# A change to a kernel

A Trainium2 kernel in raw Bass for eight cores. Each change is traced through the code before it is run; then its result is given, and at the end why.

## The inputs

From the reference program:

~~~python
D_MODEL = 1024
BATCH = 1
SEQ = 1024
DEPTH = 1
DEC_BATCH = 8
DEC_SEQ = 1
PAST_LEN = 2048
PAGE_SIZE = 128
SSM_EXPAND = 2
D_INNER = SSM_EXPAND * D_MODEL
SSM_HEAD_DIM = 64
SSM_HEADS = D_INNER // SSM_HEAD_DIM
SSM_GROUPS = 4
SSM_HPG = SSM_HEADS // SSM_GROUPS
D_STATE = 128
CONV_W = 4
CONV_DIM = D_INNER + 2 * SSM_GROUPS * D_STATE
SSD_CHUNK = 128
SB_HEAD_DIM = 64
SB_HEADS = D_MODEL // SB_HEAD_DIM
SB_KV_HEADS = 4
SB_REP = SB_HEADS // SB_KV_HEADS
SB_Q_BLOCK = 128
SB_SCALE = SB_HEAD_DIM ** -0.5
SB_BIAS_INIT = -7.0
D_FF = 4 * D_MODEL
DEEPNORM_ALPHA = (2.0 * DEPTH) ** 0.25
DEEPNORM_BETA = (8.0 * DEPTH) ** -0.25
LN_EPS = 1e-5
RMS_EPS = 1e-5
IN_SIZES = (D_INNER, CONV_DIM, SSM_HEADS, SB_HEADS * SB_HEAD_DIM,
            SB_KV_HEADS * SB_HEAD_DIM, SB_KV_HEADS * SB_HEAD_DIM, 2 * D_MODEL)
IN_DIM = sum(IN_SIZES)
IN_SPLITS = tuple(int(s) for s in np.cumsum(IN_SIZES)[:-1])
kernel_name = "hybrid_ssd_stickbreak_deepnorm_step"
~~~

The reference program's inputs, by name, type and shape, before any split over the cores:

~~~text
x_prompt: float32 [1, 1024, 1024]
x_sample: float32 [8, 1, 1024]
cache_k: float32 [1, 160, 128, 4, 64]
cache_v: float32 [1, 160, 128, 4, 64]
state_ssm: float32 [1, 8, 32, 64, 128]
state_conv: float32 [1, 8, 3, 3072]
page_table: int32 [8, 16]
w_in: float32 [1, 1024, 8736]
conv_w: float32 [1, 4, 3072]
conv_b: float32 [1, 3072]
dt_bias: float32 [1, 32]
a_log: float32 [1, 32]
d_skip: float32 [1, 32]
ssm_norm_w: float32 [1, 2048]
w_ssm_br: float32 [1, 2048, 1024]
w_attn_br: float32 [1, 1024, 1024]
sb_logit_bias: float32 [1, 16]
w_out: float32 [1, 1024, 1024]
ln1_g: float32 [1, 1024]
ln1_b: float32 [1, 1024]
w_up: float32 [1, 1024, 4096]
w_down: float32 [1, 4096, 1024]
ln2_g: float32 [1, 1024]
ln2_b: float32 [1, 1024]
~~~

## The kernel

This version passes the check below. Parts that the changes do not touch are left out, as marked.

~~~python
from contextlib import ExitStack
import numpy as np
import concourse.bass as bass
from concourse import mybir
F32 = mybir.dt.float32
F32R = mybir.dt.float32r
I32 = mybir.dt.int32
ACT = mybir.ActivationFunctionType
ALU = mybir.AluOpType
AX_X = mybir.AxisListType.X
NCORES = 8
D = 1024
SEQ = 1024
NDEC = 8
KT = D // 128
OWN = SEQ // NCORES
OWN0 = SEQ - OWN
NT = SEQ + 2
W = OWN + 1
NCH = SEQ // 128
HALF = NCH // 2
D_INNER = 2048
XT = D_INNER // 128
HEADS = 32
GROUPS = 4
CONV_DIM = D_INNER + 2 * GROUPS * 128
CT = CONV_DIM // 128
# ... lines 28 to 39 left out
NPIECE = NT // 3
PIECES = [(n * NPIECE, (n + 1) * NPIECE) for n in range(3)]
RAWLEN = 3 + SEQ + 4
ACCLEN = RAWLEN - 3
CW = 4 + W
RAWC = 3 + OWN + 4
ACCC = RAWC - 3
NTAIL = 7
U_DT = 0
U_B = U_DT + 1
U_Q = U_B + GROUPS
U_K = U_Q + KT
U_V = U_K + 2
U_C = U_V + 2
U_SLOT = U_C + GROUPS
U_GATE = U_SLOT + 2 * XT
# ... lines 56 to 58 left out
U_UP = U_OUT + KT
U_DOWN = U_UP + UPT
N_UNIT = U_DOWN + 4 * KT
SPLIT = ([U_DT] + [U_B + n for n in range(GROUPS)] + [U_K, U_K + 1, U_V, U_V + 1]
# ... lines 63 to 68 stand in the diff
OBANKS = 5
CENTRE = ((0, 1), (1, 2), (2, 4), (4, 6), (6, 8))
C_ID, C_TRI, C_KEEP, C_FAR, C_ONE, C_LIVE, C_ROW = 0, 128, 256, 384, 512, 640, 650
C_SEL, C_SELJ, C_LATER, C_FOLD, C_END = 651, 779, 795, 923, 939
def build(nc):
    def din(name, shape, dt=F32):
        return nc.dram_tensor(name, shape, dt, kind="ExternalInput").ap()
# ... lines 76 to 81 stand in the diff
    convp_in = din("convp", [128, CT, 8])
    headp_in = din("headp", [HEADS, 2])
    colp_in = din("colp", [128, 3 * 16 + 4 * KT])
    sbd_in = din("sbd", [128, 1])
    pages_in = din("pages", [128, PAGES], I32)
    cache_k = din("cache_k", [N_POOL * 128, 256])
    cache_v = din("cache_v", [N_POOL * 128, 256])
    h0_in = din("h0", [128, XT, 128])
    y_out = dout("y", [128, KT, W])
    kv_out = dout("kv", [128, 4, W])
    hl_out = dout("hl", [XT, 128, 128])
    tail_out = dout("tail", [128, CT, NTAIL])
    hd_out = dout("hd", [128, XT, 128])
    cum_scr = nc.dram_tensor("cum_scr", [HEADS, OWN], F32, kind="Internal").ap()
    with ExitStack() as ctx:
# ... lines 97 to 103 left out
        xh = sb("xh", [128, KT, NT], F32R)
        xl = sb("xl", [128, KT, NT], F32R)
        late = nc.alloc_sbuf_tensor_at("late", [128, 2 * KT * NT], F32, offset=x_at)
        xo = sb("xo", [128, KT, CW])
        ring = sb("ring", [128, RING, KT, 128])
# ... lines 109 to 130 left out
        raw = sb("raw", [128, RAWLEN + 1])
# ... lines 132 to 140 left out
        tail = sb("tail_sb", [128, CT, NTAIL])
        y1 = sb("y1", [128, 2, W])
        sqacc = sb("sqacc", [128, W])
        t2 = sb("t2", [128, W])
        small = sb("small", [128, 64])
        PS = ctx.enter_context(nc.psum_tensor("PS", [128, 8, 512], F32))
# ... lines 147 to 169 left out
        CE = cut(big, 1024, 2, 2, 128)
# ... lines 171 to 195 left out
        s_w = [sem(f"s_w{n}") for n in range(RING + MORE)]
        s_cst, s_convp, s_par = sem("s_cst"), sem("s_convp"), sem("s_par")
        s_own, s_xo = sem("s_own"), sem("s_xo")
        s_xh, s_xl, s_wh, s_wl = sem("s_xh"), sem("s_xl"), sem("s_wh"), sem("s_wl")
        s_ptab, s_pidx = sem("s_ptab"), sem("s_pidx")
        s_kpg, s_vpg = sem("s_kpg"), sem("s_vpg")
        s_cumw, s_out = sem("s_cumw"), sem("s_out")
        s_h0in, s_hdo = [sem(f"s_h0in{n}") for n in range(4)], [sem(f"s_hdo{n}") for n in range(4)]
        s_kh, s_kl, s_qh, s_ql = sem("s_kh"), sem("s_kl"), sem("s_qh"), sem("s_ql")
        s_cumr = [sem("s_cumr0"), sem("s_cumr1")]
        s_hlo = sem("s_hlo")
        s_unit = sem("s_unit")
        s_raw, s_conv, s_silu, s_tail = sem("s_raw"), sem("s_conv"), sem("s_silu"), sem("s_tail")
        s_rawc, s_convc, s_siluc = sem("s_rawc"), sem("s_convc"), sem("s_siluc")
        s_init = sem("s_init")
# ... lines 211 to 216 left out
        s_wdT, s_wdc, s_od, s_odc = sem("s_wdT"), sem("s_wdc"), sem("s_od"), sem("s_odc")
        s_vtr, s_vtok = sem("s_vtr"), sem("s_vtok")
        s_cb, s_cbm, s_diag, s_bc, s_bcc = sem("s_cb"), sem("s_cbm"), sem("s_diag"), sem("s_bc"), sem("s_bcc")
# ... lines 220 to 224 left out
        s_wtr, s_wtc, s_pv, s_pvc = sem("s_wtr"), sem("s_wtc"), sem("s_pv"), sem("s_pvc")
        s_xtr, s_xw, s_st, s_hl, s_hl1 = sem("s_xtr"), sem("s_xw"), sem("s_st"), sem("s_hl"), sem("s_hl1")
        s_y, s_y1, s_pd, s_ydm, s_yd, s_h = sem("s_y"), sem("s_y1"), sem("s_pd"), sem("s_ydm"), sem("s_yd"), sem("s_h")
# ... lines 228 to 235 left out
        place, loads, before = [], [], []
        for u in range(N_UNIT):
            n = (u - U_GATE) % len(s_w)
            further = u >= U_GATE and n >= RING
            at = n if further else (U_GATE + n if u >= U_GATE else u) % RING
# ... lines 241 to 244 left out
        def tile_at(u):
            return ring[:, place[u]] if place[u] < RING else more[place[u] - RING]
# ... lines 247 to 259 left out
        def _(sp):
            def load(u):
                old = before[u]
                if old in SPLIT and place[u] < RING:
                    sp.wait_ge(s_wl, SPLIT.index(old) + 1)
# ... lines 265 to 274 stand in the diff
            sp.dma_start(convp[:, :, :], convp_in).then_inc(s_convp, 16)
            load(2)
# ... lines 277 to 285 stand in the diff
                    sp.dma_start(kv_out[:, 2:4, :], vT[:, :, OWN0:OWN0 + W]).then_inc(s_out, 16)
            sp.wait_ge(s_tail, CT)
            sp.dma_start(tail_out, tail[:, :, :]).then_inc(s_out, 16)
            for lo in range(0, KT, 2):
                hi = lo + 2
                sp.wait_ge(*normed(1, hi - 2))
                sp.wait_ge(*normed(1, hi - 1))
                sp.dma_start(y_out[:, lo:hi, :], res[:, lo:hi, :]).then_inc(s_out, 16)
            sp.wait_ge(s_out, 16 * 7)
            for n in range(4):
                sp.wait_ge(s_hdo[n], 16 * (XT // 4))
            sp.wait_ge(s_hlo, 16 * XT)
        @block.tensor
        def _(pe):
            mm, tr = nc.tensor.matmul, nc.tensor.transpose
            def passes(out, place, k, hi, lo, start, stop):
                w_hi, w_lo = wh[:, place, k, :], wl[:, place, k, :]
# ... lines 303 to 319 stand in the diff
                        op.then_inc(s_unit, 1)
                    for f in between:
                        f(i)
# ... lines 323 to 325 left out
            def own_tokens(u, out, before=0):
                w = weights(u)
                for k in range(KT):
                    op = mm(out, w[:, k, :], xo[:, k, 4 - before:CW], start=(k == 0), stop=(k == KT - 1))
                op.then_inc(s_unit, 1)
            def turn_tokens(src, b0):
# ... lines 332 to 345 stand in the diff
            pe.wait_ge(s_raw, 1)
            all_tokens(U_B + 2, 3)
            turn_b(1)
            pe.wait_ge(s_raw, 2)
            all_tokens(U_B + 3, 0)
            turn_b(2)
            pe.wait_ge(s_raw, 3)
            pe.wait_ge(s_xo, 16)
# ... lines 354 to 359 left out
            def turn_dt():
# ... lines 361 to 364 left out
                tr(PS[:, 6, 256:288], dtr[:, OWN0:SEQ], ident[0:HEADS, 0:HEADS])
                tr(PS[:, 6, 288:320], dtu[:, 0:OWN], ident[0:HEADS, 0:HEADS])
                for n in range(2):
                    op = mm(PS[:, 6, 320 + 16 * n:336 + 16 * n], sel, dtl[:, 16 * n:16 * n + 16], start=True, stop=True)
                op.then_inc(s_dtT, 1)
            def key_scores(c):
                pe.wait_ge(s_kst, 4 * c + 4)
                for jb in range(4):
                    op = mm(PS[32 * jb:32 * jb + 32, 3, :], qbd[:, c, :], kst[:, jb, :], start=(c == 0), stop=(c == 1))
# ... lines 374 to 401 left out
            mm(PS[:, 7, 0:1], later, ld[:, 0:1], start=True, stop=True).then_inc(s_later, 1)
# ... lines 403 to 417 left out
            for n in range(GROUPS):
                if n == 3:
                    pe.wait_ge(s_rawc, 1)
                own_tokens(U_C + n, PS[:, n % 3, 0:CW], 4)
                if n == 0:
                    pe.wait_ge(s_odv, 1)
                    for c in range(2):
                        op = mm(PS[:, 7, 256 + 16 * c:272 + 16 * c], odv[:, 128 * c:128 * c + 128], fold, start=True, stop=True)
                    op.then_inc(s_odt, 1)
            pe.wait_ge(s_odc, 4)
            turn_tokens(vT[:, 0, :], 6).then_inc(s_vtr, 1)
            Y, PV, SIN, SOWN = (PS[:, 7, 128 * n:128 * n + 128] for n in range(4))
            def out_y(t):
                pe.wait_ge(s_M, t + 1)
                pe.wait_ge(s_CE, t + 1)
                pe.wait_ge(s_hl, t + 1)
                if t:
                    pe.wait_ge(s_y1, t)
                y = [PS[64 * h:64 * h + 64, 7, 0:128] for h in range(2)]
                for h in range(2):
                    mm(y[h], xdt[:, t % 2, 64 * h:64 * h + 64], M[:, t % 2, h, :], start=True, stop=False)
                for h in range(2):
                    op = mm(y[h], hst[:, t % 2, 64 * h:64 * h + 64], CE[:, t % 2, h, :], start=False, stop=True)
                op.then_inc(s_y, 1)
            def turn_weights(t):
                pe.wait_ge(s_we, t + 1)
                turn_tokens(zb, 5).then_inc(s_wtr, 1)
# ... lines 445 to 453 stand in the diff
                        kv = 2 * (n // 4) + k
                        op = mm(PS[64 * k:64 * k + 64, 7, 128:256], vtok[:, HALF * half + kb, 64 * kv:64 * kv + 64],
                                wts[:, 512 * k + 128 * kb:512 * k + 128 * kb + 128], start=(kb == 0), stop=(kb == HALF - 1))
                op.then_inc(s_pv, 1)
            def scores(t):
                n, half = t // 2, 1 - t % 2
                if t:
                    pe.wait_ge(s_ab, t)
                else:
                    pe.wait_ge(s_vtok, 2)
                pe.wait_ge(s_ql, n + 1)
                pe.wait_ge(s_kl, n // 4 + 1)
                keys = slice(512 * half, 512 * half + 512)
                for i, (a, b) in enumerate(((0, 0), (0, 1), (1, 0))):
                    for k in range(2):
                        rows = slice(64 * k, 64 * k + 64)
                        op = mm(PS[:, 3 + k, :], qsplit[rows, a, :], ksplit[rows, b, keys], start=(i == 0), stop=(i == 2))
                op.then_inc(s_sc, 1)
            def turn_x(t):
                pe.wait_ge(s_silu, GROUPS + t + 1)
                pe.wait_ge(s_wtc, t + 1)
                turn_tokens(xs, 5).then_inc(s_xtr, 1)
            def state(t):
                g = t // (XT // GROUPS)
                pe.wait_ge(s_xw, 2 * t + 2)
                pe.wait_ge(s_pvc, t + 1)
                for c in range(NCH):
                    op = mm(SIN if c < NCH - 1 else SOWN, btok[:, c, 128 * g:128 * g + 128], xw[:, 128 * c:128 * c + 128],
                            start=(c in (0, NCH - 1)), stop=(c >= NCH - 2))
                op.then_inc(s_st, 1)
            def slot_zero_b0():
                turn_tokens(vT[:, 1, :], 3).then_inc(s_vtr, 1)
            def slot_zero_b1():
                pe.wait_ge(s_siluc, GROUPS)
                pe.wait_ge(s_vtok, 1)
                for g in range(GROUPS):
                    op = mm(PS[:, 7, 128 * g:128 * g + 128], bown[:, g, 0:OWN], cown[:, g, 0:OWN], start=True, stop=True)
# ... lines 491 to 493 left out
                for n in range(2 * GROUPS):
                    op = mm(PS[:, 5 + n // 4, 128 * (n % 4):128 * (n % 4) + 128], ones, diag[:, n, :], start=True, stop=True)
                op.then_inc(s_bc, 1)
            for t in range(XT):
                u = U_SLOT + 2 * t
                if t == 0:
                    pe.wait_ge(s_kv, 4)
                elif t == 1:
                    pe.wait_ge(s_bcc, 1)
                else:
# ... lines 504 to 523 stand in the diff
                else:
                    pe.wait_ge(s_rawc, GROUPS)
                all_tokens(u + 1, 0, [between])
                if t:
                    state(t - 1)
            def out_units(o, us, src, ready=None):
                if o >= OBANKS:
                    pe.wait_ge(*evacuated(o - OBANKS))
                for n, u in enumerate(us):
                    w = weights(u)
                    for k in range(KT):
# ... lines 535 to 537 left out
                        op = mm(PS[:, o % OBANKS, 0:W], w[:, k, :], src[:, i, :], start=(i == 0),
                                stop=(i == KT * len(us) - 1))
                    op.then_inc(s_unit, 1)
            last = XT - 1
            for n in range(2 * KT):
                if n == 0:
                    pe.wait_ge(s_raw, GROUPS + XT)
                if n == 3:
                    pe.wait_ge(s_ab, XT)
                out_units(O_GATE + n, [U_GATE + n], xo[:, :, 4:CW])
                if n == 1:
                    out_y(last - 1)
                    pe.wait_ge(s_xw, 2 * last)
                    turn_weights(last)
                if n == 3:
                    attend(last)
                    turn_x(last)
                if n == 6:
                    state(last)
                if n == 9:
                    out_y(last)
            pe.wait_ge(s_pvc, XT)
            for n in range(KT):
                out_units(O_ATT + n, [U_ATT + n], aT)
                if n == 3:
                    pe.wait_ge(s_h, 4 * XT)
                    mm(PS[:, 6, 0:W], ones, sqacc[:, :], start=True, stop=True).then_inc(s_rms, 1)
            for n in range(KT):
                out_units(O_SSM + n, [U_SSM + 2 * n, U_SSM + 2 * n + 1], hT)
            def mean(l, o):
                pe.wait_ge(s_acc, 5 * l + 5)
                mm(PS[:, 6, 0:W], ones, racc, start=True, stop=False)
                for n in (KT - 2, KT - 1):
                    pe.wait_ge(*evacuated(o + n))
                    op = mm(PS[:, 6, 0:W], ones, res[:, n, :], start=False, stop=(n == KT - 1))
                op.then_inc(s_mean, 1)
            def variance(l):
                for c, (lo, hi) in enumerate(CENTRE):
                    pe.wait_ge(s_sqs, len(CENTRE) * l + c + 1)
                    for n in range(lo, hi):
                        op = mm(PS[:, 7, 0:W], ones, sqs[:, n, :], start=(n == 0), stop=(n == KT - 1))
# ... lines 579 to 594 left out
        def _(act):
            def fn(out, in_, f, **kw):
                return nc.scalar.activation(out, in_, f, **kw)
            def split_w(u):
                i = SPLIT.index(u)
                act.wait_ge(*loaded(u))
                if i >= SETS:
                    act.wait_ge(s_unit, SPLIT[i - SETS] + 1)
                nc.scalar.copy(wh[:, i % SETS], tile_at(u)).then_inc(s_wh, 1)
            def split_x(k):
                act.wait_ge(s_x[k], 16)
                nc.scalar.copy(xh[:, k, :], xin[k]).then_inc(s_xh, 1)
            def keep_raw(i, ct, b0):
                if i:
                    act.wait_ge(s_conv, 4 * i)
                    act.wait_ge(s_tail, i if i <= GROUPS else i + GROUPS)
                nc.scalar.copy(raw[:, 3:3 + 2 * NPIECE].rearrange("p (a b) -> p a b", a=2), PS[:, b0:b0 + 2, 0:NPIECE])
                nc.scalar.copy(raw[:, 3 + 2 * NPIECE:3 + SEQ], PS[:, b0 + 2, 0:SEQ - 2 * NPIECE])
                nc.scalar.copy(raw[:, 3 + SEQ:6 + SEQ], convp[:, ct, 5:8])
                nc.scalar.copy(raw[:, RAWLEN - 1:RAWLEN], PS[:, b0 + 2, SEQ - 2 * NPIECE:SEQ + 1 - 2 * NPIECE]).then_inc(s_raw, 1)
            def conv_silu(i, own):
                act.wait_ge(s_conv, 4 * i + 4)
                fn(own[:, 0:OWN], xs[:, OWN0:SEQ], ACT.Silu)
                fn(own[:, OWN:OWN + 1], xs[:, ACCLEN - 1:ACCLEN], ACT.Silu).then_inc(s_own, 1)
                act.wait_ge(s_own, i + 1)
                fn(xs[:, :], xs[:, :], ACT.Silu).then_inc(s_silu, 1)
            def keep_all(n, dst, b0):
                act.wait_ge(s_unit, U_K + n + 1)
                nc.scalar.copy(dst.rearrange("p (a b) -> p a b", a=3), PS[:, b0:b0 + 3, 0:NPIECE]).then_inc(s_kv, 1)
            act.wait_ge(s_w[0], 16)
# ... lines 625 to 633 stand in the diff
            split_w(U_B + 1)
            act.wait_ge(s_unit, U_B + 1)
            keep_raw(0, 16, 3)
            split_w(U_B + 2)
# ... lines 638 to 642 left out
            act.wait_ge(s_unit, U_B + 2)
            keep_raw(1, 17, 0)
            split_w(U_B + 3)
# ... lines 646 to 652 left out
            act.wait_ge(s_unit, U_B + 3)
            keep_raw(2, 18, 3)
            act.wait_ge(s_dt, 11)
            fn(dte[:, 0:OWN0], dtv[:, 1:OWN0 + 1], ACT.Exp).then_inc(s_dta, 1)
            fn(dte[:, OWN0:SEQ], dtu[:, 0:OWN], ACT.Exp, bias=dtu[:, OWN - 1:OWN], scale=-1.0).then_inc(s_dta, 1)
            fn(dtl[:, SEQ:SEQ + 1], dtl[:, SEQ:SEQ + 1], ACT.Exp).then_inc(s_dta, 1)
            conv_silu(2, bown[:, 2, :])
            act.wait_ge(s_unit, U_B + 4)
            keep_raw(3, 19, 0)
            def keep_q(n):
                act.wait_ge(s_unit, U_Q + n + 1)
                nc.scalar.copy(qT[:, n, :], PS[:, 3 + n % 3, 0:W]).then_inc(s_qev, 1)
# ... lines 665 to 672 left out
            act.wait_ge(s_cumw, 16)
# ... lines 674 to 690 left out
            for n in range(GROUPS):
                act.wait_ge(s_unit, U_C + n + 1)
                nc.scalar.copy(rawc[:, n, 0:3 + OWN], PS[:, n % 3, 1:4 + OWN])
                nc.scalar.copy(rawc[:, n, 3 + OWN:6 + OWN], convp[:, 20 + n, 5:8])
                nc.scalar.copy(rawc[:, n, RAWC - 1:RAWC], PS[:, n % 3, 4 + OWN:5 + OWN]).then_inc(s_rawc, 1)
# ... lines 696 to 703 left out
            def attention_softplus(t):
                n = t // 2
                act.wait_ge(s_sc, t + 1)
                if t == 0:
                    act.wait_ge(s_tail, 2 * GROUPS)
                    act.wait_ge(s_odc, 4)
# ... lines 710 to 723 left out
            def keep_weights(t):
# ... lines 725 to 727 left out
                nc.scalar.copy(wts, PS[:, 5:7, :].rearrange("p a b -> p (a b)")).then_inc(s_wtc, 1)
            def split_keys(c):
# ... lines 730 to 732 left out
                else:
                    act.wait_ge(s_sc, XT // 2)
                nc.scalar.copy(ksplit[:, 0, :], kT[:, c, 0:SEQ]).then_inc(s_kh, 1)
            def split_queries(n):
# ... lines 737 to 742 left out
                nc.scalar.copy(qsplit[:, 0, :], qT[:, n, 0:OWN]).then_inc(s_qh, 1)
            def store_state(t):
                act.wait_ge(s_pd, 4 * t + 4)
                act.dma_start(hd_out[:, t, :], h0[:, t % 4, :]).then_inc(s_hdo[t % 4], 16)
            def load_state(t):
# ... lines 748 to 762 stand in the diff
                fn(CE[:, t % 2], CE[:, t % 2], ACT.Exp).then_inc(s_ceexp, 1)
            def slot_silu(t):
                if t >= 2:
                    act.wait_ge(s_y1, t - 1)
                    act.wait_ge(s_yd, t - 1)
                conv_silu(GROUPS + t, xown[:, t % 2, :])
            split_keys(0)
            for t in range(XT):
                u = U_SLOT + 2 * t
                if t:
                    act.wait_ge(s_unit, u)
                    keep_raw(GROUPS + t - 1, t - 1, 0)
                act.wait_ge(s_unit, u + 1)
# ... lines 776 to 778 left out
                nc.scalar.copy(hT[:, t, :], PS[:, 5, 0:W]).then_inc(s_zg, 1)
                if t == 0:
                    split_queries(0)
                if t:
                    attention_exp(t - 1)
# ... lines 784 to 790 stand in the diff
                if t:
                    keep_weights(t - 1)
                    act.preload_act_table_set("silu_and_others")
# ... lines 794 to 798 left out
                if t % 2 and t + 1 < XT:
                    split_queries((t + 1) // 2)
                if t == XT // 2 - 1:
                    split_keys(1)
            last = XT - 1
            store_state(last - 1)
            act.wait_ge(s_unit, U_GATE)
            keep_raw(GROUPS + last, last, 0)
            attention_exp(last)
            decay_exp(last)
            def gate(n):
                act.wait_ge(s_unit, U_GATE + n + 1)
# ... lines 811 to 813 left out
            keep_weights(last)
            slot_silu(last)
# ... lines 816 to 820 left out
            def norm_tail(l):
                for c, (lo, hi) in enumerate(CENTRE):
                    act.wait_ge(s_ctr, len(CENTRE) * l + c + 1)
                    fn(sqs[:, lo:hi, :], res[:, lo:hi, :], ACT.Square).then_inc(s_sqs, 1)
# ... lines 825 to 831 left out
            for n in range(UPT):
                act.wait_ge(s_unit, U_UP + n + 1)
# ... lines 834 to 836 left out
        def _(dve):
            v = nc.vector
            tt, ts, stt, copy = v.tensor_tensor, v.tensor_scalar, v.scalar_tensor_tensor, v.tensor_copy
            def split_w(u):
                i = SPLIT.index(u)
                dve.wait_ge(s_wh, i + 1)
                tt(wl[:, i % SETS], tile_at(u), wh[:, i % SETS].bitcast(F32), ALU.subtract).then_inc(s_wl, 1)
            def split_x(k):
                dve.wait_ge(s_xh, k + 1)
                tt(xl[:, k, :], xin[k], xh[:, k, :].bitcast(F32), ALU.subtract).then_inc(s_xl, 1)
            v.memset(wh[:, 0, :, HEADS:128].bitcast(F32), 0.0).then_inc(s_init, 1)
            v.memset(wl[:, 0, :, HEADS:128].bitcast(F32), 0.0).then_inc(s_init, 1)
            v.memset(small[:, 0:1], EPS).then_inc(s_init, 1)
            v.memset(raw[:, 0:3], 0.0).then_inc(s_init, 1)
            v.memset(sqacc[:, :], 0.0).then_inc(s_init, 1)
            v.memset(qbd[:, :, :], 0.0).then_inc(s_init, 1)
            def conv(i, ct):
                dve.wait_ge(s_raw, i + 1)
                if 0 < i <= GROUPS:
# ... lines 856 to 861 stand in the diff
                    stt(xs[:, :], raw[:, k:k + ACCLEN], convp[:, ct, k:k + 1], xs[:, :], ALU.mult, ALU.add).then_inc(s_conv, 1)
            def keep_b(j):
                dve.wait_ge(s_btr, j + 1)
                copy(btok[:, :, 128 * j:128 * j + 128],
                     PS[:, 6:8, :].rearrange("p a (c n) -> p (a c) n", n=128)).then_inc(s_btok, 1)
# ... lines 867 to 875 stand in the diff
            dve.wait_ge(s_unit, U_DT + 1)
            ts(dtr.rearrange("p (a b) -> p a b", a=3), PS[0:HEADS, 0:3, 0:NPIECE], headp[:, 0:1], None, ALU.add).then_inc(s_dt, 1)
            split_w(U_B + 1)
# ... lines 879 to 882 left out
            split_w(U_B + 2)
# ... lines 884 to 890 left out
            split_w(U_B + 3)
# ... lines 892 to 899 left out
            v.memset(dtv[:, OWN0:OWN0 + 1], 0.0).then_inc(s_dt, 1)
            dve.wait_ge(s_dt, 9)
            one_b = cst[0:HEADS, C_ONE:C_ONE + 1]
            dve.wait_ge(s_cst, 16)
# ... lines 904 to 910 left out
            tt(dte[:, 0:SEQ], dte[:, 0:SEQ], dtr[:, 0:SEQ], ALU.mult).then_inc(s_dt, 1)
            ts(dtl[:, 0:16], selj, dtr[:, SEQ:SEQ + 1], None, ALU.mult).then_inc(s_dt, 1)
            ts(dtl[:, 16:32], selj, dtl[:, SEQ:SEQ + 1], None, ALU.mult).then_inc(s_dt, 1)
# ... lines 914 to 919 left out
            tt(tokw[:, :, :], PS[:, 6, 0:320].rearrange("p (c h) -> p c h", h=HEADS),
               live.rearrange("p (c o) -> p c o", o=1).to_broadcast([128, 10, HEADS]), ALU.mult).then_inc(s_tokw, 1)
            copy(dec[:, :, :].rearrange("p a b -> p (a b)"), PS[:, 6, 320:352]).then_inc(s_dec, 1)
            dve.wait_ge(s_qev, KT)
            for c in range(2):
                for k in range(2):
                    copy(qbd[64 * k:64 * k + 64, c, 8 * c + 4 * k:8 * c + 4 * k + 4],
                         qT[64 * k:64 * k + 64, 4 * c:4 * c + 4, OWN]).then_inc(s_qbd, 1)
            for i in range(8):
# ... lines 929 to 931 left out
                copy(kst[:, i % 4, :], PS[:, 6 + i % 2, :]).then_inc(s_kst, 1)
# ... lines 933 to 939 left out
            copy(small[:, 48:49], PS[:, 7, 0:1]).then_inc(s_dd, 1)
# ... lines 941 to 944 left out
            copy(wdT.rearrange("p x j h -> p (x j h)"), PS[:, 6, :]).then_inc(s_wdc, 1)
            dve.wait_ge(s_od, 1)
            copy(odv, PS[:, 7, 0:256]).then_inc(s_odv, 1)
            dve.wait_ge(s_odt, 1)
            for c in range(2):
                for k in range(2):
                    at = 256 + 16 * c + 8 * c + 4 * k
                    copy(aT[64 * k:64 * k + 64, 4 * c:4 * c + 4, OWN], PS[64 * k:64 * k + 64, 7, at:at + 4]).then_inc(s_odc, 1)
# ... lines 953 to 961 left out
            def split_keys(c):
                dve.wait_ge(s_kh, c + 1)
                tt(ksplit[:, 1, :], kT[:, c, 0:SEQ], ksplit[:, 0, :].bitcast(F32), ALU.subtract).then_inc(s_kl, 1)
            def split_queries(n):
                dve.wait_ge(s_qh, n + 1)
                tt(qsplit[:, 1, :], qT[:, n, 0:OWN], qsplit[:, 0, :].bitcast(F32), ALU.subtract).then_inc(s_ql, 1)
            for n, b0 in enumerate((6, 3)):
# ... lines 969 to 972 left out
                copy(vtok[:, :, 128 * n:128 * n + 128],
                     PS[:, b0:b0 + 2, :].rearrange("p a (c d) -> p (a c) d", d=128)).then_inc(s_vtok, 1)
            dve.wait_ge(s_cb, 1)
            tt(cbm, PS[:, 7, :].rearrange("p (g l) -> p g l", g=GROUPS),
               tri.rearrange("p (o l) -> p o l", o=1).to_broadcast([128, GROUPS, 128]), ALU.mult).then_inc(s_cbm, 1)
            dve.wait_ge(s_bc, 1)
            copy(bcd, PS[:, 5:7, :]).then_inc(s_bcc, 1)
            def out_y(t):
                dve.wait_ge(s_y, t + 1)
                if t >= 2:
                    dve.wait_ge(s_h, 4 * (t - 2) + 1)
                stt(y1[:, t % 2, 0:OWN], xown[:, t % 2, 0:OWN], dskip[:, t:t + 1], PS[:, 7, 0:128], ALU.mult,
                    ALU.add).then_inc(s_y1, 1)
            def keep_output(t):
                n = t // 2
                dve.wait_ge(s_pv, t + 1)
                if t % 2:
                    dve.wait_ge(s_pvc, t)
                    tt(aT[:, n, 0:OWN], aT[:, n, 0:OWN], PS[:, 7, 128:256], ALU.add).then_inc(s_pvc, 1)
                else:
                    copy(aT[:, n, 0:OWN], PS[:, 7, 128:256]).then_inc(s_pvc, 1)
            def weigh_x(t):
# ... lines 995 to 997 left out
                if t >= 2:
                    dve.wait_ge(s_y, t - 1)
                tt(xw.rearrange("p (c h d) -> p c h d", h=2, d=64), PS[:, 5:7, :].rearrange("p a (c h d) -> p (a c) h d", h=2, d=64),
                   tokw[:, 0:NCH, 2 * t:2 * t + 2].rearrange("p c (h o) -> p c h o", o=1).to_broadcast([128, NCH, 2, 64]),
                   ALU.mult).then_inc(s_xw, 1)
                tt(xdt[:, t % 2, :].rearrange("p (h d) -> p h d", d=64), PS[:, 6, 384:512].rearrange("p (h d) -> p h d", d=64),
                   tokw[:, 8, 2 * t:2 * t + 2].rearrange("p (h o) -> p h o", o=1).to_broadcast([128, 2, 64]),
                   ALU.mult).then_inc(s_xw, 1)
            def attention_sums(t):
                upper = t % 2 == 0
                heads = lb.rearrange("p (k s) -> p k s", k=2)
                own = heads[:, :, 512 - OWN:512]
                of_own = lambda m: m.rearrange("p (o s) -> p o s", o=1).to_broadcast([128, 2, OWN])
# ... lines 1011 to 1023 left out
                if upper:
                    copy(carry, heads[:, :, 0]).then_inc(s_carry, 1)
# ... lines 1026 to 1028 left out
            def decays(t):
                dve.wait_ge(s_cumr[t % 2], 16 * (t // 2 + 1))
                if t >= 2:
                    dve.wait_ge(s_y, t - 1)
# ... lines 1033 to 1035 left out
            def decays_cb(t):
                dve.wait_ge(s_ceexp, t + 1)
                dve.wait_ge(s_cbm, 1)
                g = t // (XT // GROUPS)
                tt(M[:, t % 2], M[:, t % 2], cbm[:, g:g + 1, :].to_broadcast([128, 2, 128]), ALU.mult).then_inc(s_M, 1)
            def keep_state(t):
                dve.wait_ge(s_st, t + 1)
                if t >= 2:
                    dve.wait_ge(s_y, t - 1)
                if t:
                    dve.wait_ge(s_hlo, 16 * t)
                copy(hst[:, t % 2, :], PS[:, 7, 256:384])
                dve.wait_ge(s_cend, t + 1)
                tt(hlast[:, :].rearrange("p (h d) -> p h d", d=64), PS[:, 7, 256:384].rearrange("p (h d) -> p h d", d=64),
                   cend[:, 2 * t:2 * t + 2].rearrange("p (h o) -> p h o", o=1).to_broadcast([128, 2, 64]),
                   ALU.mult).then_inc(s_hl1, 1)
                dve.wait_ge(s_hl1, t + 1)
                tt(hlast[:, :], hlast[:, :], PS[:, 7, 384:512], ALU.add).then_inc(s_hl, 1)
            def decode_y(t):
# ... lines 1055 to 1060 left out
                stt(y1[:, t % 2, OWN:OWN + 1], xown[:, t % 2, OWN:OWN + 1], dskip[:, t:t + 1], yd, ALU.mult,
                    ALU.add).then_inc(s_yd, 1)
            for t in range(XT):
                u = U_SLOT + 2 * t
# ... lines 1065 to 1078 stand in the diff
                if t:
                    keep_state(t - 1)
                if t % 2 and t + 1 < XT:
                    split_queries((t + 1) // 2)
                if t == XT // 2 - 1:
                    split_keys(1)
            last = XT - 1
            decays(last)
            conv(GROUPS + last, last)
            out_y(last - 1)
            decays_cb(last)
            keep_output(last)
            weigh_x(last)
            decode_y(last)
            keep_state(last)
            out_y(last)
            def bank(o, n_units):
                dve.wait_ge(s_unit, n_units)
                return PS[:, o % OBANKS, 0:W]
            dve.wait_ge(s_gev, 2 * KT)
            dve.wait_ge(s_st, XT)
# ... lines 1100 to 1104 left out
            tt(gT[:, 0:KT, :], gT[:, 0:KT, :], nrm[:, 1:2, :].to_broadcast([128, KT, W]), ALU.mult).then_inc(s_gs, 1)
# ... lines 1106 to 1110 left out
            for n in range(KT):
                stt(res[:, n, :], xo[:, n, 4:CW], ALPHA, bank(O_OUT + n, U_OUT + n + 1), ALU.mult, ALU.add).then_inc(s_bev, 1)
            def norm(l):
# ... lines 1114 to 1116 left out
                for lo, hi in CENTRE:
                    tt(res[:, lo:hi, :], res[:, lo:hi, :], nrm[:, 0:1, :].to_broadcast([128, hi - lo, W]),
# ... lines 1119 to 1137 left out
        def _(pool):
            g_ = nc.gpsimd
            tt, ts, copy = g_.tensor_tensor, g_.tensor_scalar, g_.tensor_copy
            pool.dma_start(ptab[:, :], pages_in).then_inc(s_ptab, 16)
            pool.wait_ge(s_ptab, 16)
            pool.wait_ge(s_cst, 16)
            ts(pidx[:, :], ptab[:, :], 128.0, cst[:, C_ROW:C_ROW + 1], ALU.mult, ALU.add).then_inc(s_pidx, 1)
            pool.wait_ge(s_pidx, 1)
            def load_pages(cache, s):
                for n in range(PAGES):
# ... lines 1148 to 1159 stand in the diff
            load_pages(cache_v, s_vpg)
            for n in range(GROUPS):
                pool.wait_ge(s_rawc, n + 1)
                copy(tail[:, 20 + n, :], rawc[:, n, OWN:OWN + NTAIL]).then_inc(s_tail, 1)
            for n in range(2 * GROUPS):
                if n < GROUPS:
                    pool.wait_ge(s_silu, n + 1)
                    col = bown[:, n, OWN:OWN + 1]
# ... lines 1168 to 1171 left out
            def decay_c(t):
                g = t // (XT // GROUPS)
                pool.wait_ge(s_ceexp, t + 1)
                copy(cend[:, 2 * t:2 * t + 2], CE[:, t % 2, :, OWN - 1]).then_inc(s_cend, 1)
                pool.wait_ge(s_cend, t + 1)
                tt(CE[:, t % 2], CE[:, t % 2], cown[:, g:g + 1, 0:OWN].to_broadcast([128, 2, 128]), ALU.mult).then_inc(s_CE, 1)
            def decode_state(t):
                g = t // (XT // GROUPS)
                xd = small[:, 8 + t:9 + t]
                xcol = xown[:, t % 2, OWN:OWN + 1]
                pool.wait_ge(s_silu, GROUPS + t + 1)
                if t == 0:
                    pool.wait_ge(s_bcc, 1)
                    pool.wait_ge(s_dec, 1)
                pool.wait_ge(s_h0in[t % 4], 16 * (t // 4 + 1))
                tt(xd, xcol, dec[:, 0, t:t + 1], ALU.mult).then_inc(s_pd, 1)
                ts(h0[:, t % 4, :], h0[:, t % 4, :], dec[:, 1, t:t + 1], None, ALU.mult).then_inc(s_pd, 1)
                pool.wait_ge(s_pd, 4 * t + 2)
                if t:
                    pool.wait_ge(s_yd, t)
                ts(t2[:, 0:128], bcd[:, 0, 128 * g:128 * g + 128], xd, None, ALU.mult).then_inc(s_pd, 1)
                pool.wait_ge(s_pd, 4 * t + 3)
                tt(h0[:, t % 4, :], h0[:, t % 4, :], t2[:, 0:128], ALU.add).then_inc(s_pd, 1)
                pool.wait_ge(s_pd, 4 * t + 4)
                tt(t2[:, 0:128], h0[:, t % 4, :], bcd[:, 1, 128 * g:128 * g + 128], ALU.mult).then_inc(s_ydm, 1)
            def gate(t):
                pool.wait_ge(s_y1, t + 1)
                pool.wait_ge(s_yd, t + 1)
                pool.wait_ge(s_zs, t + 1)
                tt(hT[:, t, :], hT[:, t, :], y1[:, t % 2, :], ALU.mult).then_inc(s_h, 1)
                pool.wait_ge(s_h, 4 * t + 1)
                tt(t2[:, :], hT[:, t, :], hT[:, t, :], ALU.mult).then_inc(s_h, 1)
                pool.wait_ge(s_h, 4 * t + 2)
                tt(sqacc[:, :], sqacc[:, :], t2[:, :], ALU.add).then_inc(s_h, 1)
                ts(hT[:, t, :], hT[:, t, :], nrmw[:, t:t + 1], None, ALU.mult).then_inc(s_h, 1)
            for t in range(XT + 1):
                if t:
                    keep_tail(GROUPS + t - 1, t - 1)
                    decay_c(t - 1)
                if t >= 2:
                    gate(t - 2)
                if t:
                    decode_state(t - 1)
                if t:
                    pool.wait_ge(s_hl, t)
                    pool.dma_start(hl_out[t - 1], hlast[:, :]).then_inc(s_hlo, 16)
            gate(XT - 1)
            for n in range(KT):
                pool.wait_ge(s_bev, KT + n + 1)
# ... lines 1221 to 1234 left out
def _tile(w):
    return w.reshape(KT, 128, 128).transpose(1, 0, 2).reshape(128, KT * 128)
def _columns(v):
    return v.reshape(-1, 128).T
# ... lines 1239 to 1280 left out
def kernel(x_prompt, x_sample, cache_k, cache_v, state_ssm, state_conv, page_table,
# ... lines 1282 to 1287 left out
    shared = {
        "wdt": w_in0[:, COL_DT:COL_DT + HEADS].reshape(KT, 128, HEADS).transpose(1, 0, 2),
        "w": _weight_tiles(w_in0, f(w_ssm_br)[0], f(w_attn_br)[0], f(w_out)[0], f(w_up)[0], f(w_down)[0]),
        "headp": np.stack([f(dt_bias)[0], f(a_log)[0]], axis=1),
        "colp": np.concatenate([np.repeat(f(d_skip)[0].reshape(16, 2), 64, axis=1).T,
# ... lines 1293 to 1296 left out
        "cache_k": f(cache_k)[0].reshape(N_POOL * 128, 256),
        "cache_v": f(cache_v)[0].reshape(N_POOL * 128, 256),
# ... lines 1299 to 1302 left out
    for c in range(NCORES):
        n = OWN * (c + 1)
        x = np.zeros((NT, D), np.float32)
        x[SEQ - n:SEQ] = f(x_prompt)[0, :n]
# ... lines 1307 to 1312 stand in the diff
            "h0": f(state_ssm)[0, c].reshape(XT, 128, 128).transpose(1, 0, 2),
        }
        in_maps.append({**shared, **{k: np.ascontiguousarray(a) for k, a in own.items()}})
# ... lines 1316 to 1318 left out
    rows = lambda a: a.transpose(2, 1, 0).reshape(a.shape[2], -1)
# ... lines 1320 to 1322 left out
    tail = [rows(r[c]["tail"]) for c in range(NCORES)]
    prompt = lambda a: np.concatenate([b[:OWN] for b in a])
    sample = lambda a: np.stack([b[OWN:OWN + 1] for b in a])
    kv = (4, HD)
    return (
        prompt(y)[None],
        sample(y),
        prompt(k).reshape(1, 1, SEQ, *kv),
        prompt(v).reshape(1, 1, SEQ, *kv),
        np.ascontiguousarray(r[-1]["hl"].transpose(0, 2, 1)).reshape(1, 1, HEADS, 64, 128),
        tail[-1][None, None, 0:3],
        sample(k).reshape(1, NDEC, 1, *kv),
        sample(v).reshape(1, NDEC, 1, *kv),
        np.stack([r[c]["hd"].transpose(1, 0, 2).reshape(HEADS, 64, 128) for c in range(NCORES)])[None],
        np.stack([t[4:7] for t in tail])[None],
    )
~~~

## The check

Each version is built for the chip and then run in the instruction-level simulator with its race detector on. The run must end, and the outputs must be finite and agree with the reference within bounds. A version can fail by a data race, a semaphore race, a deadlock, NaN or inf, wrong values, a read of memory that it has not written, or a refusal by the build. The simulator fills memory that was never written with NaN and refuses most reads of bytes that still belong to an earlier tile.

## Change 1, to the kernel above

~~~diff
--- before.py
+++ after.py
@@ -63,6 +63,8 @@
          + [U_SLOT + 2 * t + 1 for t in range(XT)])
 RING = 5
 SETS = 2
+LAG = 2
+WARM = 28
 MORE = (2 * KT * NT - (UPT + 2 * KT) * W) // (KT * 128)
 O_GATE, O_ATT, O_SSM, O_OUT, O_UP = 0, 2 * KT, 3 * KT, 4 * KT, 5 * KT
 O_DOWN = O_UP + UPT
@@ -76,6 +78,7 @@
     def dout(name, shape):
         return nc.dram_tensor(name, shape, F32, kind="ExternalOutput").ap()
     x_in = din("x", [128, KT, NT])
+    xo_in = din("xown_in", [128, KT, CW])
     w_in = din("w", [N_UNIT - 1, 128, KT * 128])
     wdt_in = din("wdt", [128, KT, HEADS])
     cst_in = din("cst", [128, C_END])
@@ -265,10 +268,20 @@
                 elif old is not None:
                     sp.wait_ge(s_unit, old + 1)
                 sp.dma_start(tile_at(u).rearrange("p k n -> p (k n)"), w_in[u - 1]).then_inc(s_w[place[u]], 16)
+            def load_cum(t):
+                if t >= 2:
+                    sp.wait_ge(s_y, t - 1)
+                else:
+                    sp.wait_ge(s_odc, 4)
+                    sp.wait_ge(s_cumw, 16)
+                sp.dma_start(CE[:, t % 2].rearrange("p h l -> p (h l)"),
+                              cum_scr[2 * t:2 * t + 2].rearrange("h l -> (h l)").rearrange("(o n) -> o n", o=1)
+                              .to_broadcast([128, 2 * OWN])).then_inc(s_cumr[t % 2], 16)
             sp.dma_start(wdt, wdt_in).then_inc(s_w[0], 16)
             for k in range(KT):
+                if k == LAG:
+                    load(1)
                 sp.dma_start(xin[k], x_in[:, k, :]).then_inc(s_x[k], 16)
-            load(1)
             sp.dma_start(headp[:, :], headp_in).then_inc(s_par, 16)
             sp.dma_start(colp[:, :], colp_in).then_inc(s_par, 16)
             sp.dma_start(sbd[:, :], sbd_in).then_inc(s_par, 16)
@@ -277,9 +290,12 @@
             sp.dma_start(cst[:, :], cst_in).then_inc(s_cst, 16)
             for u in range(3, RING):
                 load(u)
-            sp.dma_start(xo[:, :, :], x_in[:, :, OWN0 - 4:OWN0 + W]).then_inc(s_xo, 16)
+            sp.dma_start(xo[:, :, :], xo_in).then_inc(s_xo, 16)
             for u in range(RING, N_UNIT):
                 load(u)
+                t, odd = divmod(u - U_SLOT - RING - 1, 2)
+                if not odd and 0 <= t < XT:
+                    load_cum(t)
                 if u == U_SLOT + 2:
                     sp.wait_ge(s_kv, 4)
                     sp.dma_start(kv_out[:, 0:2, :], kT[:, :, OWN0:OWN0 + W]).then_inc(s_out, 16)
@@ -303,17 +319,12 @@
                 mm(out, w_hi, hi, start=start, stop=False)
                 mm(out, w_hi, lo, start=False, stop=False)
                 return mm(out, w_lo, hi, start=False, stop=stop)
-            def all_tokens(u, b0, between=(), k_outer=False):
+            def all_tokens(u, b0, between=()):
                 i_split = SPLIT.index(u)
                 pe.wait_ge(s_wl, i_split + 1)
-                if k_outer:
-                    order = [(k, n) for k in range(KT) for n in range(3)]
-                else:
-                    order = [(k, n) for n in range(3) for k in range(KT)]
+                order = [(k, n) for n in range(3) for k in range(KT)]
                 for i, (k, n) in enumerate(order):
                     lo, hi = PIECES[n]
-                    if k_outer:
-                        pe.wait_ge(s_xl, k + 1)
                     op = passes(PS[:, b0 + n, 0:NPIECE], i_split % SETS, k, xh[:, k, lo:hi], xl[:, k, lo:hi], k == 0,
                                 k == KT - 1)
                     if i == len(order) - 1:
@@ -332,14 +343,31 @@
                 for c in range(NCH):
                     op = tr(PS[:, b0 + c // 4, 128 * (c % 4):128 * (c % 4) + 128], src[:, 128 * c:128 * c + 128], ident)
                 return op
-            all_tokens(U_DT, 0, k_outer=True)
-            pe.wait_ge(s_cst, 16)
+            def step_of_unit(u, b0, k):
+                for n, (lo, hi) in enumerate(PIECES):
+                    op = passes(PS[:, b0 + n, 0:NPIECE], SPLIT.index(u), k, xh[:, k, lo:hi], xl[:, k, lo:hi], k == 0,
+                                k == KT - 1)
+                if k == KT - 1:
+                    op.then_inc(s_unit, 1)
+            pe.wait_ge(s_init, 5)
+            for _ in range(WARM):
+                mm(PS[:, 7, 0:128], sqacc[:, 0:128], sqacc[:, 0:128], start=True, stop=True)
+            pe.wait_ge(s_wl, 1)
+            for k in range(KT + LAG):
+                if k < KT:
+                    pe.wait_ge(s_xl, k + 1)
+                    step_of_unit(U_DT, 0, k)
+                if k == LAG:
+                    pe.wait_ge(s_wl, 2)
+                if k >= LAG:
+                    step_of_unit(U_B, 3, k - LAG)
             def turn_b(j):
+                if j == 0:
+                    pe.wait_ge(s_cst, 16)
                 pe.wait_ge(s_silu, j + 1)
                 if j:
                     pe.wait_ge(s_btok, j)
                 turn_tokens(xs, 6).then_inc(s_btr, 1)
-            all_tokens(U_B, 3)
             pe.wait_ge(s_dt, 1)
             all_tokens(U_B + 1, 0)
             turn_b(0)
@@ -445,9 +473,7 @@
             def attend(t):
                 n, half = t // 2, 1 - t % 2
                 pe.wait_ge(s_wtc, t + 1)
-                if t:
-                    pe.wait_ge(s_y1, t)
-                else:
+                if t == 0:
                     pe.wait_ge(s_cbm, 1)
                 for kb in range(HALF):
                     for k in range(2):
@@ -504,20 +530,21 @@
                     pe.wait_ge(s_xw, 2 * t - 2)
                 own_tokens(u, PS[:, 5, 0:W])
                 def between(i):
-                    if i == 5 and t >= 2:
-                        out_y(t - 2)
                     if i == KT - 1 and t == 0:
                         slot_zero_b0()
                     if i == (KT - 1 if t > 1 else KT + 4) and t:
                         pe.wait_ge(s_zg, t + 1)
                         turn_weights(t - 1)
-                    if i == (KT + 3 if t else KT + 5):
+                    if i == KT + 5 and t == 0:
                         scores(t)
                     if i == 2 * KT - 1:
                         if t == 0:
                             slot_zero_b1()
                         else:
+                            scores(t)
                             attend(t - 1)
+                            if t >= 2:
+                                out_y(t - 2)
                             turn_x(t - 1)
                 if t:
                     pe.wait_ge(s_raw, GROUPS + t)
@@ -625,9 +652,9 @@
             act.wait_ge(s_init, 1)
             nc.scalar.copy(wh[:, 0, :, 0:HEADS], wdt).then_inc(s_wh, 1)
             for k in range(KT):
+                if k == LAG:
+                    split_w(U_B)
                 split_x(k)
-                if k == KT - 1:
-                    split_w(U_B)
             act.wait_ge(s_par, 48)
             fn(headp[:, 1:2], headp[:, 1:2], ACT.Exp).then_inc(s_dta, 1)
             act.wait_ge(s_convp, 16)
@@ -748,15 +775,6 @@
                 if t >= 4:
                     act.wait_ge(s_hdo[t % 4], 16 * (t // 4))
                 act.dma_start(h0[:, t % 4, :], h0_in[:, t, :]).then_inc(s_h0in[t % 4], 16)
-            def load_cum(t):
-                if t >= 2:
-                    act.wait_ge(s_y, t - 1)
-                else:
-                    act.wait_ge(s_odc, 4)
-                    act.wait_ge(s_cumw, 16)
-                act.dma_start(CE[:, t % 2].rearrange("p h l -> p (h l)"),
-                              cum_scr[2 * t:2 * t + 2].rearrange("h l -> (h l)").rearrange("(o n) -> o n", o=1)
-                              .to_broadcast([128, 2 * OWN])).then_inc(s_cumr[t % 2], 16)
             def decay_exp(t):
                 act.wait_ge(s_seg, 2 * t + 2)
                 fn(M[:, t % 2], M[:, t % 2], ACT.Exp)
@@ -784,7 +802,6 @@
                     decay_exp(t - 1)
                 if t + 1 < XT:
                     split_w(u + 3)
-                load_cum(t)
                 if t >= 2:
                     store_state(t - 2)
                 load_state(t)
@@ -856,6 +873,8 @@
                     dve.wait_ge(s_btr, i)
                 elif i:
                     dve.wait_ge(s_xtr, i - GROUPS)
+                if i < GROUPS:
+                    copy(tail[:, ct, :], raw[:, SEQ:SEQ + NTAIL]).then_inc(s_tail, 1)
                 ts(xs[:, :], raw[:, 0:ACCLEN], convp[:, ct, 0:1], convp[:, ct, 4:5], ALU.mult, ALU.add).then_inc(s_conv, 1)
                 for k in range(1, 4):
                     dve.wait_ge(s_conv, 4 * i + k)
@@ -867,9 +886,9 @@
             dve.wait_ge(s_wh, 1)
             tt(wl[:, 0, :, 0:HEADS], wdt, wh[:, 0, :, 0:HEADS].bitcast(F32), ALU.subtract).then_inc(s_wl, 1)
             for k in range(KT):
+                if k == LAG:
+                    split_w(U_B)
                 split_x(k)
-                if k == KT - 1:
-                    split_w(U_B)
             dve.wait_ge(s_init, 6)
             dve.wait_ge(s_par, 48)
             dve.wait_ge(s_dta, 1)
@@ -1065,14 +1084,14 @@
                 if t:
                     decays(t - 1)
                     conv(GROUPS + t - 1, t - 1)
-                if t >= 2:
-                    out_y(t - 2)
                 if t:
                     decays_cb(t - 1)
                 if t + 1 < XT:
                     split_w(u + 3)
                 if t:
                     keep_output(t - 1)
+                    if t >= 2:
+                        out_y(t - 2)
                     weigh_x(t - 1)
                     decode_y(t - 1)
                 attention_sums(t)
@@ -1148,12 +1167,11 @@
                     pool.indirect_dma_start(out=page[:, n, :], out_offset=None, in_=cache,
                                             in_offset=bass.IndirectOffsetOnAxis(ap=pidx[:, n:n + 1], axis=0)).then_inc(s, 16)
             pool.wait_ge(s_xl, KT)
+            pool.wait_ge(s_xo, 16)
             load_pages(cache_k, s_kpg)
             def keep_tail(i, ct):
                 pool.wait_ge(s_raw, i + 1)
                 copy(tail[:, ct, :], raw[:, SEQ:SEQ + NTAIL]).then_inc(s_tail, 1)
-            for j in range(GROUPS):
-                keep_tail(j, 16 + j)
             pool.wait_ge(s_dt, 11)
             pool.dma_start(cum_scr, dtu[:, 0:OWN]).then_inc(s_cumw, 16)
             pool.wait_ge(s_ktr, 8)
@@ -1307,6 +1325,7 @@
         x[SEQ] = f(x_sample)[c, 0]
         own = {
             "x": x.T.reshape(KT, 128, NT).transpose(1, 0, 2),
+            "xown_in": x[OWN0 - 4:OWN0 + W].T.reshape(KT, 128, CW).transpose(1, 0, 2),
             "cst": _constants(c),
             "convp": np.concatenate([conv, f(state_conv)[0, c]], axis=0).reshape(8, CT, 128).transpose(2, 1, 0),
             "pages": np.broadcast_to(f(page_table)[c], (128, PAGES)),
~~~

### Trace

1. Hunks in order.
- Constants `LAG = 2`, `WARM = 28`.
- New DRAM input `xown_in` [128, KT, CW].
- SP: `load_cum` arrives from ACT (CE, `cum_scr`, `s_cumr`); `load(1)` moves between the x loads.
- SP: `xo` now comes from `xo_in`; `load_cum(t)` follows `load(U_SLOT+6+2t)`.
- PE: `all_tokens` loses `k_outer`.
- PE: warm matmuls into bank 7; U_DT (banks 0-2) interleaved with U_B (banks 3-5); the `s_cst` wait moves into `turn_b(0)`.
- PE `attend`: the `s_y1` wait is removed.
- PE slot: `out_y(t-2)` moves from i == 5 to after `attend(t-1)`; `scores(t)` moves later (banks 3, 4).
- ACT: `split_w(U_B)` moves to k == LAG; `load_cum` is removed.
- DVE: `conv` copies the tail for i < 4; `split_w(U_B)` moves; `out_y(t-2)` follows `keep_output(t-1)`.
- Pool: waits `s_xo`; four `keep_tail` calls are removed.
- Host: `xown_in` is added.

2. Prologue. SP issues x0, x1, `load(1)`, x2 onward. ACT and DVE both run split_x(0), split_x(1), `split_w(U_B)`, split_x(2). The counts match: DT gives `s_wl` 1 and U_B gives 2. PE at k=0 waits `s_xl` 1; at k=2 it waits `s_xl` 3, then `s_wl` 2, and runs U_B step 0; k=9 runs U_B step 7. U_DT increments `s_unit` at k=7 and U_B at k=9, so the unit order holds. The sets are index 0 and 1 of two, so neither overwrites the other. Each k opens or continues a group in its own bank, three banks per unit, and no second `start` falls inside an open group. Closed by `pe.wait_ge(s_wl, 2)`.

3. Warm matmuls. `sqacc` is [128, 129] F32, cleared by the fifth `s_init` increment; `pe.wait_ge(s_init, 5)` covers it. They write bank 7, columns 0:128, which nothing else uses yet. Pool's write to `sqacc` comes only after many PE results. Closed.

4. `xown_in`. OWN0 = 896, so rows 892..1024 are 133 = CW. The `s_xo` increment stays 16, and Pool's added wait is met by an SP load that has only first-time ring loads before it. Closed.

5. `s_tail` now has two incrementing engines. Can a Pool increment meet a wait meant for DVE? `keep_raw(1..3)` waits for 1, 2, 3. Pool's first increment needs `s_rawc` 1, which ACT produces after `keep_raw(3)`, so only DVE can serve those waits. `attention_softplus(0)` waits for 8, which needs four from each; the ninth needs `s_raw` 5. `keep_raw(4)` also waits `s_conv` 16, behind all four DVE copies. SP's final 24 = 4 + 4 + 16. The copy reads raw 1024:1031 of a 1032-wide buffer after `s_raw` i+1. Closed.

6. `load_cum` on SP: can it block a weight load that PE needs? For t=2 it follows `load(U_SLOT+10)` and waits `s_y` 1, which is `out_y(0)` in PE slot 2. That slot uses units U_SLOT+4 and +5, and the split in it uses U_SLOT+7; all are already issued. t=15 follows U_SLOT+36, which is U_GATE+4, while slot 15 uses +30 and +31. No cycle. The earlier contents of `CE` for t=0, 1 lie in `big`, whose other cuts are left out; the printed `s_odc` and `s_cumw` waits moved along. For t ≥ 2, `s_y` t-1 covers PE's read of that half, and Pool's and ACT's uses precede it through `s_CE`.

7. New order in slot t ≥ 2. PE: `scores(t)`, `attend(t-1)`, `out_y(t-2)`, `turn_x(t-1)`, then `state(t-1)`. DVE: `keep_output(t-1)`, `out_y(t-2)`, `weigh_x(t-1)`, `decode_y(t-1)`. The two orders agree, so there is no deadlock here. Pool's `gate(t-2)` needs `s_y1` t-1 before `decode_state(t-1)`; DVE issues `out_y(t-2)` before `decode_y(t-1)`. Closed.

8. Does `attend(t-1)` still come after DVE's earlier reads of bank 7? `keep_state(t-2)` reads columns 256:512 at the end of DVE slot t-1. `attend` waits `s_wtc` t, from `keep_weights(t-1)` on ACT, which follows `decay_exp(t-1)` with `act.wait_ge(s_seg, 2 * t + 2)`. Presumably that is met by `decays(t-1)`, first in DVE slot t, though the incrementing lines are left out. On that reading the removed wait costs nothing inside the loop.

9. Now bank 7 after `attend(t-1)`. It writes `PS[..., 7, 128:256]` and increments `s_pv`. DVE then reads it: `copy(aT[:, n, 0:OWN], PS[:, 7, 128:256]).then_inc(s_pvc, 1)`, or the `tt` form for odd head halves. PE's next instructions are `out_y(t-2)`, writing `PS[64h:64h+64, 7, 0:128]`. Which wait orders that write after the DVE read? For t=2, `out_y(0)` waits `s_M` 1, `s_CE` 1 and `s_hl` 1, with no `s_y1` wait. For t=8, `out_y(6)` waits `s_M` 7, `s_CE` 7, `s_hl` 7, `s_y1` 6. All of these come from slot 7 or earlier work, while the read in question is `keep_output(7)`, which brings `s_pvc` to 8. No wait in `out_y` names `s_pvc`. The first that does is `state(t-1)` with `pe.wait_ge(s_pvc, t + 1)`, after `out_y`.

10. Are disjoint columns enough? The Trainium skill's PSUM page says two engines on the same bank and 32-partition quadrant at once collide whatever the columns, and that guarding must be by bank, or bank × quadrant. Both accesses cover all 128 partitions of bank 7. The old order kept to this: `out_y(t-2)` came early, `attend` waited `s_y1`, `state` waited `s_pvc`. The new order releases DVE through `s_pv` and immediately lets PE write the same bank. The operands of `out_y(t-2)` come from the previous slot, so PE will normally not be held back.

11. The tail repeats the fault the other way. At n == 1 PE runs `out_y(last-1)`, and at n == 3 `attend(last)`. DVE reads Y in `out_y(last-1)` after `conv(GROUPS + last, last)`. `attend(last)` waits only `s_wtc` 16. Its chain through `decay_exp(last)` reaches `decays(last)`, which DVE issues before that read. The wait that covered it was `pe.wait_ge(s_y1, t)`, now removed. The printed lines leave PE's write and DVE's read of bank 7 unordered.

12. After DVE's `out_y(t-2)` read, `state(t-1)` waits `s_xw` 2t, issued by `weigh_x(t-1)` behind that read, so that pair is safe. `scores(t)` still waits `s_ab` t before refilling banks 3 and 4.

13. Forecast. Step 9 ranks first: from slot 2 on, PE writes bank 7 in `out_y(t-2)` while DVE may be reading it in `keep_output(t-1)`, with no wait between. Step 11 is a second case at the end. The bytes are disjoint, so values need not change, and a detector that looks only at bytes would let it through; the check counts bank conflicts as races. The expected failure is a PSUM bank conflict.

Verdict before the run: it fails with a data race (chance of passing: 24 in 100).

### Result

The version failed with a data race.

~~~text
PsumBankConflict: PSUM bank conflict (core 0): DVE READ(PS) and the earlier PE WRITE(PS) both use PSUM bank 7, partitions 0-31, and nothing orders them: the earlier instruction is PE instruction #1192 and engine DVE is only synchronized with PE instructions through #1189.
Prior Instruction I-1758 :  PE Matmult out=[dt.float32@PS_set+3584:[[4096, 64], [1, 128]]] in=[dt.float32@big_set+1024:[[4608, 128], [1, 128]], dt.float32@hst_set:[[256, 128], [1, 64]]] start_tensor_calc=False stop_tensor_calc=True tile_size=(128, 64) tile_position=(0, 0) 
Current Instruction I-6204 : DVE TensorTensor wait:S[s_pvc]>=1 out=[dt.float32@qT_set:[[1032, 128], [1, 128]]] in=[dt.float32@qT_set:[[1032, 128], [1, 128]], dt.float32@PS_set+3712:[[4096, 128], [1, 128]]] op=AluOpType.add  update:S[s_pvc]++1
~~~

## Trying a fix

Step 9 found it: `PS_set+3584` is bank 7, column 0, written by `out_y(0)`; the DVE add at `+3712` is `keep_output(1)`. PE must wait for `s_pvc` t before `out_y(t - 2)`. Step 11's tail pair likewise needs `s_y1` at `last` before `attend(last)`.

~~~diff
--- before.py
+++ after.py
@@ -545,4 +545,5 @@
                             attend(t - 1)
                             if t >= 2:
+                                pe.wait_ge(s_pvc, t)
                                 out_y(t - 2)
                             turn_x(t - 1)
@@ -578,4 +579,5 @@
                     turn_weights(last)
                 if n == 3:
+                    pe.wait_ge(s_y1, last)
                     attend(last)
                     turn_x(last)
~~~

`keep_output(t - 1)` brings `s_pvc` to t and precedes DVE's `out_y(t - 2)`, so the loop wait closes the pair without a cycle. `out_y(last - 1)` brings `s_y1` to `last` before `keep_output(last)`, so the tail wait can be met too. Putting the `s_pvc` wait inside `out_y` would need another count in the tail. The remaining risk is the chain through `s_seg`, whose increments are left out, and later uses of `CE` that the first fault hid. Chance of passing: 86 in 100.

The patched version passed the check.

The pass confirms both waits together: no bank conflict, no deadlock, though the patched version was not run on a chip. They cure the fault and give up the overlap of `out_y(t - 2)` with `keep_output(t - 1)`. The tail wait was not tested alone. "PE must wait for `s_pvc` t" is one cure, not the only one: moving `out_y(t - 2)` back before `attend(t - 1)` on PE and before `keep_output(t - 1)` on DVE, with the old `s_y1` wait in `attend`, also orders the pair. Moving it on PE alone with that wait would deadlock, since DVE would reach `out_y(t - 2)` only after `keep_output(t - 1)`, which needs `attend(t - 1)`.

## Why change 1 failed

The deciding rule is on the Trainium skill's PSUM page: two engines on one bank × 32-partition quadrant at once collide, whatever the columns. Before the change, `out_y` came at `i == 5`, `attend` waited `s_y1` and `state` waited `s_pvc`, so PE and DVE took turns in the bank. A chip would be harmed when the accesses overlap: that page measures `PSUM_COLLISION` and mostly wrong reads.

The trace in hindsight. The forecast was right. Step 9 decided it and step 10 supplied the bank rule.

Step 13 is false for a chip where it says "The bytes are disjoint, so values need not change": the measured collisions gave readers mostly wrong data at disjoint columns too.

Step 8 rested on the left-out lines that increment `s_seg`, step 6 on left-out cuts of `big`. The patched version passes with both left as they were, which agrees with them but does not show the lines.

Step 11's tail fault was not the one reported. The patched version orders that pair by `pe.wait_ge(s_y1, last)`, and no run shows what happens without it.

To carry over. When an access to a PSUM bank is moved, check that each access by another engine to the same bank and 32-partition quadrant is ordered before or after it, even at disjoint columns. A semaphore raised by one PE write does not cover a later PE write to that bank.
